# A change to a kernel

A Trainium2 kernel in Tile for eight cores. Each change is traced through the code before it is run; then its result is given, and at the end why.

## The inputs

From the reference program:

~~~python
D_MODEL = 2048
BATCH = 1
SEQ = 256
DEPTH = 1
GRID_W = 64
CTX_LEN = 256
MIX_WIDTH = D_MODEL
RWKV_WIDTH = D_MODEL // 2
RWKV_HEAD = 64
RWKV_HEADS = RWKV_WIDTH // RWKV_HEAD
W_LORA = 64
A_LORA = 64
G_LORA = 128
GMLP_WIDTH = MIX_WIDTH - RWKV_WIDTH
GMLP_GROUPS = 16
GMLP_GROUP = GMLP_WIDTH // GMLP_GROUPS
CHUNK = 128
D_FF = 5632
N_MOD = 9
RWKV_IN = 3 * RWKV_WIDTH + W_LORA + A_LORA + G_LORA
IN_WIDTH = RWKV_IN + 2 * GMLP_WIDTH
RWKV_SPLITS = (RWKV_WIDTH, 2 * RWKV_WIDTH, 3 * RWKV_WIDTH,
               3 * RWKV_WIDTH + W_LORA, 3 * RWKV_WIDTH + W_LORA + A_LORA)
ALPHA = (2.0 * DEPTH) ** 0.25
BETA = (8.0 * DEPTH) ** -0.25
LN_EPS = 1e-5
GN_EPS = 64e-5
kernel_name = "hymba_rwkv7_gmlp_macaron_deepnorm_dit"
_first_inputs = setup_float32
_narrow_inputs = setup_float32
~~~

The reference program's inputs, by name, type and shape, before any split over the cores:

~~~text
x: bfloat16 [1, 256, 2048]
c: bfloat16 [1, 2048]
ctx: bfloat16 [1, 256, 2048]
c_ctx: bfloat16 [2048]
w_ada: bfloat16 [1, 2048, 18432]
b_ada: bfloat16 [1, 18432]
ln_g: bfloat16 [1, 3, 2048]
ln_b: bfloat16 [1, 3, 2048]
ffn_a_wi: bfloat16 [1, 2048, 11264]
ffn_a_wo: bfloat16 [1, 5632, 2048]
ffn_b_wi: bfloat16 [1, 2048, 11264]
ffn_b_wo: bfloat16 [1, 5632, 2048]
w_in: bfloat16 [1, 2048, 5376]
mu_shift: bfloat16 [1, 3328]
w0: bfloat16 [1, 2, 1024]
w_up: bfloat16 [1, 2, 64, 1024]
a0: bfloat16 [1, 2, 1024]
a_up: bfloat16 [1, 2, 64, 1024]
g_up: bfloat16 [1, 128, 1024]
k_k: bfloat16 [1, 1024]
k_a: bfloat16 [1, 1024]
r_k: bfloat16 [1, 16, 64]
gn_g: bfloat16 [1, 1024]
gn_b: bfloat16 [1, 1024]
gm_ln_g: bfloat16 [1, 1024]
gm_ln_b: bfloat16 [1, 1024]
gm_ws: bfloat16 [1, 16, 128, 128]
gm_bs: bfloat16 [1, 16, 128]
w_out: bfloat16 [1, 2048, 2048]
~~~

## The kernel

This version passes the check below.

~~~python
import ml_dtypes
import numpy as np
import concourse.bass as bass
from concourse import mybir
OP = mybir.AluOpType
AF = mybir.ActivationFunctionType
BF = mybir.dt.bfloat16
F32 = mybir.dt.float32
RG = [list(range(8))]
ALPHA = 2.0 ** 0.25
LN_EPS = 1e-5
GN_EPS = 64e-5
LOGW = -0.5 * float(np.exp(-0.5))
GELU_C = 0.7978845608028654
D = 2048
FF = 704
T = 256
def input_shard_spec():
    return {}
def _consts():
    p = np.arange(128)
    ident = np.eye(128)
    block = (p[:, None] // 64 == p[None, :] // 64) * 1.0
    a = p % 64
    j = np.arange(64)
    pre = (a[:, None] < j[None, :]) * 1.0
    post = (a[:, None] > j[None, :]) * 1.0
    eq = (a[:, None] == j[None, :]) * 1.0
    masks = [np.concatenate([pre, post], 1), np.concatenate([pre + eq, post + eq], 1)]
    lv = []
    for s in range(6):
        same = (a[:, None] >> (s + 1)) == (j[None, :] >> (s + 1))
        up_p = ((a[:, None] >> s) & 1) == 1
        up_j = ((j[None, :] >> s) & 1) == 1
        lv.append((same & up_p & ~up_j, same & ~up_p & up_j))
    for low, upp in lv:
        masks.append(np.concatenate([low, upp], 1) * 1.0)
    masks.append(np.concatenate([lv[0][1], lv[0][0]], 1) * 1.0)
    cls = [(p % 4 == q) for q in range(4)] + [(p % 2 == 0), (p % 2 == 1)]
    cls = np.stack(cls, 1) * 1.0
    sel = np.zeros((128, 128))
    sel[0, :64] = 1
    sel[1, 64:] = 1
    arr = np.concatenate([ident, block, eq, cls, np.zeros((128, 2)), sel, ident - block / 64], 1)
    return arr.astype(ml_dtypes.bfloat16), np.concatenate(masks, 1).astype(ml_dtypes.bfloat16)
def kernel(tc, ins, outs):
    nc = tc.nc
    V, S, G, PE = nc.vector, nc.scalar, nc.gpsimd, nc.tensor
    psp = nc.sync.partition_id()
    pact = nc.scalar.partition_id()
    pdve = nc.vector.partition_id()
    SYNC = mybir.DependencyInfo(mybir.DependencyClass.Sync, mybir.DependencyReason.DATA)
    ET = mybir.EngineType
    with tc.sbuf_pool(name="sb", bufs=1) as pool, tc.psum_pool(name="ps", bufs=1) as pp, \
            tc.manual_schedule(engines={ET.PE, ET.DVE, ET.Activation}):
        def st(name, shape, dt=BF, tag=None, bufs=None):
            kw = {}
            if tag:
                kw["tag"] = tag
            if bufs:
                kw["bufs"] = bufs
            return pool.tile(shape, dt, name=name, **kw)
        cnt = [0]
        def ps(tag, bufs, shape=(128, 512), dt=F32):
            cnt[0] += 1
            return pp.tile(list(shape), dt, name=f"ps{cnt[0]}", tag=tag, bufs=bufs)
        def pf():
            return ps("ffn", 2)
        def pd():
            return ps("dn", 2)
        def p1(dt=F32, n=512):
            return ps("s1", 4, (128, n), dt)
        def mm(out, lhsT, rhs, start, stop):
            PE.matmul(out, lhsT, rhs, start=start, stop=stop, skip_group_check=True)
        def tt(eng, out, a, b, op):
            eng.tensor_tensor(out, a, b, op=op)
        def after(a, b):
            tc.add_manual_dep(a.ins, b.ins.name, SYNC, reason="order")
        def xchg(out, in_, stream=None, **kw):
            with tc.collective(replica_groups=RG, shared_outs=[out], sems=1, stream=stream) as cc:
                (recv,) = cc.sems
                inc = cc.remote_dma_broadcast_einops(out, in_, remote_sem=recv, **kw)
                cc.wait_inc(recv, inc, acquire=[out])
                return cc.last_trigger
        def xchg2(outs_, in_, compute, **kw):
            with tc.collective(replica_groups=RG, shared_outs=outs_, sems=2) as cc:
                incs = []
                for half in range(2):
                    yield from compute(half)
                    incs.append(cc.remote_dma_broadcast_einops(outs_[half], in_(half), remote_sem=cc.sems[half], **kw))
                for half in range(2):
                    cc.wait_inc(cc.sems[half], incs[half], acquire=[outs_[half]])
        def run(g, label=None):
            for x in g:
                if label is not None and x == label:
                    return
        def weave(main, filler, every=1, label=None):
            n = 0
            for x in main:
                if label is not None and x == label:
                    return
                n += 1
                if n % every == 0:
                    next(filler, None)
        recent = []
        depth = [2]
        def ld(out, in_):
            i = nc.sync.dma_start(out=out, in_=in_)
            if len(recent) >= depth[0]:
                after(i, recent[-depth[0]])
            recent.append(i)
            return i
        carr, marr = _consts()
        NCC = carr.shape[1]
        cdram = nc.inline_tensor(carr, name="kconsts")
        mdram = nc.inline_tensor(marr, name="kmasks")
        cst = st("cst", [128, NCC])
        S.dma_start(out=cst[:], in_=cdram[:, :])
        ident = cst[:, 0:128]
        block = cst[:, 128:256]
        i64 = cst[:, 256:320]
        cls = cst[:, 320:326]
        sel2 = cst[0:2, 328:456]
        center = cst[:, 456:584]
        cT = st("cT", [128, 2, 16])
        S.dma_start(out=cT[:, 0, :], in_=ins["c"][0].rearrange("(p k) -> p k", k=16))
        S.dma_start(out=cT[:, 1, :], in_=ins["c_ctx"].rearrange("(p k) -> p k", k=16))
        wada_v = ins["w_ada"][0].rearrange("(p k) n -> p k n", k=16)
        wada = {}
        def load_wada(j):
            ts_ = []
            for kh in range(2):
                if j < 5:
                    t = st(f"wada{j}{kh}", [128, 8, 256], tag="wada", bufs=4)
                else:
                    t = st(f"wada{j}{kh}", [128, 8, 256], tag=f"w{'gu'[j % 2]}{(j - 5) // 2}{kh}")
                ld(t[:], wada_v[:, kh * 8:kh * 8 + 8, bass.ds(psp * 256 + j * 2048, 256)])
                ts_.append(t)
            wada[j] = ts_
        xin = {}
        def load_x(s):
            xin[s] = st(f"in_{s}", [128, 2, D], tag="in", bufs=2)
            for b in range(2):
                ld(xin[s][:, b], ins[s][0][b * 128:b * 128 + 128, :])
        bada = st("bada", [18, 128])
        bview = ins["b_ada"][0].rearrange("(j n) -> j n", j=9)
        for i in range(2):
            S.dma_start(out=bada[i * 9:i * 9 + 9, :], in_=bview[:, bass.ds(pact * 256 + i * 128, 128)])
        load_wada(0)
        load_wada(1)
        load_x("x")
        def load_wi(nm, grps):
            wi = ins[f"ffn_{nm}_wi"][0].rearrange("(k p) n -> p k n", p=128)
            w = {}
            for grp in grps:
                for kh in range(2):
                    ks = slice(kh * 8, kh * 8 + 8)
                    if grp < 2:
                        for q, off in (("g", 0), ("u", 5632)):
                            w[q, grp, kh] = st(f"w{q}{nm}{grp}{kh}", [128, 8, 256], tag=f"w{q}{grp}{kh}")
                            ld(w[q, grp, kh][:], wi[:, ks, bass.ds(psp * FF + off + grp * 256, 256)])
                    else:
                        t = st(f"wt{nm}{kh}", [128, 8, 384], tag=f"wt{kh}")
                        ld(t[:, :, 0:192], wi[:, ks, bass.ds(psp * FF + 512, 192)])
                        ld(t[:, :, 192:256], wi[:, ks, bass.ds(psp * FF + 5632 + 640, 64)])
                        ld(t[:, :, 256:384], wi[:, ks, bass.ds(psp * FF + 5632 + 512, 128)])
                        w["t", kh] = t
            return w
        def load_wo(nm):
            wo = ins[f"ffn_{nm}_wo"][0]
            o = []
            for kt in range(6):
                t = st(f"wo{nm}{kt}", [128, D], tag=f"wo{kt}")
                n = 128 if kt < 5 else 64
                if n == 64:
                    G.memset(t[64:128, :], 0.0)
                ld(t[0:n, :], wo[bass.ds(psp * FF + kt * 128, n), :])
                o.append(t)
            return o
        wA = load_wi("a", (0,))
        winv = ins["w_in"][0].rearrange("(k p) n -> p k n", p=128)
        win = {}
        def load_win(nm):
            off = {"wag": 3072, "k": 1024, "v": 2048, "r": 0, "u": 3328, "v2": 4352}[nm]
            if nm == "wag":
                win[nm] = st("win_wag", [128, 16, 256], tag="in", bufs=2)
                for kh in range(2):
                    ks = slice(kh * 8, kh * 8 + 8)
                    ld(win[nm][:, ks], winv[:, ks, off:off + 256])
            elif nm in ("u", "v2"):
                if "uv" not in win:
                    win["uv"] = st("win_uv", [128, 16, 256], tag="in", bufs=2)
                o = 0 if nm == "u" else 128
                win[nm] = win["uv"][:, :, o:o + 128]
                for kh in range(2):
                    ks = slice(kh * 8, kh * 8 + 8)
                    ld(win[nm][:, ks], winv[:, ks, bass.ds(psp * 128 + off, 128)])
            else:
                win[nm] = st(f"win_{nm}", [128, 16, 128], tag="wada", bufs=4)
                for kh in range(2):
                    ks = slice(kh * 8, kh * 8 + 8)
                    ld(win[nm][:, ks], winv[:, ks, bass.ds(psp * 128 + off, 128)])
        smask = st("smask", [128, 4, 64])
        G.memset(smask[:], 1.0)
        G.memset(smask[:, :, 0:1], 0.0)
        onesb = st("onesb", [128, 128])
        G.memset(onesb[:], 1.0 / D)
        epsc = st("epsc", [128, 2], F32)
        G.memset(epsc[:, 0:1], LN_EPS / ALPHA ** 2)
        G.memset(epsc[:, 1:2], GN_EPS)
        epg = st("epg", [128, 1], F32)
        G.memset(epg[:], 4.0 * LN_EPS)
        bT_ps = ps("s1", 4, (128, 18), BF)
        PE.transpose(bT_ps[:], bada[:], ident[0:18, 0:18])
        bT = st("bT", [128, 18], F32)
        V.tensor_copy(bT[:], bT_ps[:])
        prT = st("prT", [128, 160], F32)
        hb = st("hb", [128, 4], F32)
        kac = st("kac", [128, 2], F32)
        def params():
            prT_ps = ps("s1", 4, (128, 160), BF)
            PE.transpose(prT_ps[:, 0:64], prm[:], ident[0:64, 0:64])
            PE.transpose(prT_ps[:, 64:160], lnp[:], ident[0:96, 0:96])
            V.tensor_copy(prT[:], prT_ps[:])
            V.tensor_scalar_mul(hb[:], prT[:, 35:39], 0.5)
            V.tensor_scalar_mul(kac[:, 0:1], col(40), 0.5)
            V.tensor_scalar(kac[:, 1:2], col(40), -0.5, 1.0, op0=OP.mult, op1=OP.add)
        def col(r):
            return prT[:, r:r + 1]
        def lng(l):
            return prT[:, 64 + l * 16:64 + l * 16 + 16]
        def lnb(l):
            return prT[:, 112 + l * 16:112 + l * 16 + 16]
        cth = st("cth", [128, 32], F32)
        S.activation(cth[:], cT[:].rearrange("p a k -> p (a k)"), AF.Tanh, scale=0.5)
        cs1 = st("cs1", [128, 32], F32)
        V.scalar_tensor_tensor(cs1[:], cth[:], 1.0, cT[:].rearrange("p a k -> p (a k)"), op0=OP.add, op1=OP.mult)
        csb = st("csb", [128, 2, 16])
        V.tensor_scalar_mul(csb[:].rearrange("p a k -> p (a k)"), cs1[:], 0.5)
        prm = st("prm", [64, 128])
        G.memset(prm[:], 0.0)
        def prow(r0, ap):
            S.dma_start(out=prm[r0:r0 + ap.shape[0], :], in_=ap)
        mu3 = ins["mu_shift"][0][0:3072].rearrange("(m n) -> m n", m=3)
        prow(30, mu3[:, bass.ds(pact * 128, 128)])
        prow(33, ins["mu_shift"][0][3072:3328].rearrange("(m n) -> m n", m=2))
        prow(35, ins["w0"][0][:, bass.ds(pact * 128, 128)])
        prow(37, ins["a0"][0][:, bass.ds(pact * 128, 128)])
        for r, nm in ((39, "k_k"), (40, "k_a"), (42, "gn_g"), (43, "gn_b"), (18, "gm_ln_g"), (19, "gm_ln_b")):
            prow(r, ins[nm][0:1, bass.ds(pact * 128, 128)])
        prow(41, ins["r_k"].rearrange("a h n -> a (h n)")[:, bass.ds(pact * 128, 128)])
        lnp = st("lnp", [96, 128])
        for n, nm in enumerate(("ln_g", "ln_b")):
            S.dma_start(out=lnp[n * 48:n * 48 + 48, :], in_=ins[nm][0].rearrange("l (k p) -> (l k) p", p=128))
        modF = st("modF", [128, 9, 2, 16], F32)
        def do_mods(js, behind=None, late=False):
            n = len(js)
            own = st(f"mo{js[0]}", [128, n, 2, 2], F32)
            for jj, j in enumerate(js):
                pm = p1()
                for i in range(2):
                    for k in range(16):
                        mm(pm[:, i * 2:i * 2 + 2], wada[j][k // 8][:, k % 8, i * 128:i * 128 + 128], csb[:, :, k], k == 0, k == 15)
                bj = bT[:].rearrange("p (i j) -> p i j", j=9)[:, :, j:j + 1]
                i_ = V.tensor_tensor(own[:, jj], pm[:, 0:4].rearrange("p (i s) -> p i s", s=2), bj.broadcast_to([128, 2, 2]), op=OP.add)
                if behind is not None:
                    after(i_, behind)
                if j % 3 == 1:
                    V.tensor_scalar_add(own[:, jj], own[:, jj], 1.0)
            al = st(f"ma{js[0]}", [128, 8, n, 2, 2], F32)
            xchg(al[:], own[:], stream="mods", repeat="R p j i s -> S p R j i s")
            if late:
                return lambda: spread(js, al)
            spread(js, al)
        def spread(js, al):
            for jj, j in enumerate(js):
                for i in range(2):
                    V.tensor_copy(modF[:, j].rearrange("p s (r i) -> p s r i", i=2)[:, :, :, i],
                                  al[:, :, jj, i, :].rearrange("p r s -> p s r"))
        xT = {}
        xres = {}
        def do_transposes(s):
            xT[s] = st(f"xT_{s}", [128, 16, T], tag=f"h_{s}")
            for k in range(0, 16, 2):
                pt = ps("s1", 4, (128, 2, T), BF)
                for kk in range(2):
                    for b in range(2):
                        PE.transpose(pt[:, kk, b * 128:b * 128 + 128], xin[s][:, b, (k + kk) * 128:(k + kk + 1) * 128], ident)
                if k % 4 == 0:
                    V.tensor_copy(xT[s][:, k:k + 2, :], pt[:])
                else:
                    S.copy(xT[s][:, k:k + 2, :], pt[:])
            xres[s] = st(f"xres_{s}", [128, 16, 32], tag=f"xres_{s}")
            V.tensor_copy(xres[s][:], xT[s][:, :, bass.ds(pdve * 32, 32)])
        def modulate0(s):
            si = 0 if s == "x" else 1
            for k in range(16):
                V.tensor_scalar(xT[s][:, k, :], xT[s][:, k, :], modF[:, 1, si, k:k + 1],
                                modF[:, 0, si, k:k + 1], op0=OP.mult, op1=OP.add)
            return lambda k: xT[s][:, k, :].rearrange("p (r t) -> p r t", t=32)
        def silu_mul(nm, f, pq, n):
            a = st(f"act_{nm}{f}", [128, T], tag=f"act{f}", bufs=2 if f < 2 else 1)
            th = st(f"th_{nm}{f}", [128, T], F32, tag="th", bufs=2)
            up = pq[:, 256:512] if n == 128 else pq[64:128, 0:256]
            if n < 128:
                G.memset(a[n:128, :], 0.0)
            S.activation(th[0:n], pq[0:n, 0:256], AF.Tanh, scale=0.5)
            V.scalar_tensor_tensor(th[0:n], th[0:n], 1.0, pq[0:n, 0:256], op0=OP.add, op1=OP.mult)
            tt(V, a[0:n], th[0:n], up, OP.mult)
            return a
        def r3(ap):
            return ap.rearrange("p (r t) -> p r t", t=32)
        def up_pair(w, h, nm, grp, acts):
            pqs = [pf(), pf()]
            for kh in range(2):
                for f in range(2):
                    for half, q in enumerate("gu"):
                        for k in range(8):
                            if k == 4:
                                yield
                            mm(r3(pqs[f][:, half * 256:half * 256 + 256]), w[q, grp, kh][:, k, f * 128:f * 128 + 128],
                               h(kh * 8 + k), kh == 0 and k == 0 and half == 0, kh == 1 and k == 7)
                        yield
                    if kh == 1:
                        acts.append(silu_mul(nm, grp * 2 + f, pqs[f], 128))
            yield "pair"
        def up_last(w, h, nm, acts):
            pq = pf()
            for half in range(2):
                for k in range(16):
                    mm(r3(pq[:, half * 256:half * 256 + 256]), w["t", k // 8][:, k % 8, half * 256:half * 256 + 128], h(k), k == 0, k == 15)
                    if k % 4 == 3:
                        yield
            acts.append(silu_mul(nm, 4, pq, 128))
            pq = pf()
            for k in range(16):
                mm(r3(pq[:, 0:256]), w["t", k // 8][:, k % 8, 128:256], h(k), k == 0, k == 15)
                if k % 4 == 3:
                    yield
            acts.append(silu_mul(nm, 5, pq, 64))
            yield
        def up(w, h, nm, acts):
            yield from up_pair(w, h, nm, 0, acts)
            yield from up_pair(w, h, nm, 1, acts)
            yield from up_last(w, h, nm, acts)
        def down(o, acts, gate, nm, hs, got):
            part = st(f"part_{nm}", [128, 2, 8, 8, 32], tag=f"h_{hs}")
            got += [st(f"got_{nm}{half}", [128, 8, 8, 32], tag=f"got{half}") for half in range(2)]
            def compute(half):
                for d2 in range(4):
                    pq = pd() if d2 % 2 else pf()
                    for q in range(2):
                        dt_ = half * 8 + d2 * 2 + q
                        n = len(acts)
                        for kt in range(n):
                            mm(pq[:, q * 256:q * 256 + 256], o[kt][:, dt_ * 128:dt_ * 128 + 128], acts[kt][:], kt == 0, kt == n - 1)
                    for q in range(2):
                        dt_ = half * 8 + d2 * 2 + q
                        dst = part[:, half, :, d2 * 2 + q, :]
                        src = r3(pq[:, q * 256:q * 256 + 256])
                        if q == 0:
                            S.activation(dst, src, AF.Copy, scale=gate[:, dt_:dt_ + 1])
                        else:
                            V.tensor_scalar_mul(dst, src, gate[:, dt_:dt_ + 1])
                    yield
            yield from xchg2([g[:] for g in got], lambda half: part[:, half], compute, rearrange="R p S d t -> S p R d t")
        last_gate = [None]
        def gates(m, si, f, nm):
            gt = st(f"gt_{nm}", [128, 16], F32)
            last_gate[0] = V.tensor_scalar_mul(gt[:], modF[:, 3 * m + 2, si, :], f / ALPHA)
            return gt
        def bt_(ap, n=16):
            return ap.unsqueeze(2).broadcast_to([128, n, 32])
        def bm_(ap, n=16):
            return ap.unsqueeze(1).broadcast_to([128, n, 32])
        def lnorm(got, res, nm, out):
            y = st(f"y_{nm}", [128, 16, 32], F32, tag="m_lw")
            yb = st(f"yb_{nm}", [128, 16, 2, 32], tag="m_ex")
            stp = p1()
            for half in range(2):
                hs = slice(half * 8, half * 8 + 8)
                pq = p1()
                for r in range(8):
                    mm(pq[:, 0:256], ident, got[half][:, r].rearrange("p d t -> p (d t)"), r == 0, r == 7)
                tt(V, y[:, hs], r3(pq[:, 0:256]), res[:, hs], OP.add)
                S.activation(yb[:, hs, 1, :], y[:, hs], AF.Square)
                V.tensor_copy(yb[:, hs, 0, :], y[:, hs])
                yield
            for k in range(16):
                mm(stp[:, 0:64], onesb[:], yb[:, k].rearrange("p a t -> p (a t)"), k == 0, k == 15)
            yield
            sm = st(f"sm_{nm}", [128, 4, 32], F32, tag="sm")
            V.tensor_copy(sm[:, 0], stp[:, 0:32])
            tt(V, sm[:, 2], sm[:, 0], sm[:, 0], OP.mult)
            tt(V, sm[:, 1], stp[:, 32:64], sm[:, 2], OP.subtract)
            S.activation(sm[:, 2], sm[:, 1], AF.Ln, bias=epsc[:, 0:1])
            S.activation(sm[:, 3], sm[:, 2], AF.Exp, scale=-0.5)
            for half in range(2):
                hs = slice(half * 8, half * 8 + 8)
                tt(V, y[:, hs], y[:, hs], bm_(sm[:, 0], 8), OP.subtract)
                if half == 1:
                    yield
            for half in range(2):
                hs = slice(half * 8, half * 8 + 8)
                tt(V, y[:, hs], y[:, hs], bm_(sm[:, 3], 8), OP.mult)
                out.append(y[:, hs])
                yield
        def affine_coef(l, si, nm, m):
            ab = st(f"ab_{nm}", [128, 2, 16], F32)
            tt(V, ab[:, 0], lng(l), modF[:, 3 * m + 1, si, :], OP.mult)
            tt(V, ab[:, 1], lnb(l), modF[:, 3 * m + 1, si, :], OP.mult)
            tt(V, ab[:, 1], ab[:, 1], modF[:, 3 * m, si, :], OP.add)
            return ab
        def ln_next(got, res, nm0, ab, hs_, nm, out):
            own = st(f"ho_{nm}", [128, 16, 32], tag="ho")
            tm = st(f"tm_{nm}", [128, 16, 32], F32, tag="m_cf")
            h = st(f"h_{nm}", [128, 2, 8, 8, 32], tag=f"h_{hs_}")
            zs = []
            ln = lnorm(got, res, nm0, zs)
            def compute(half):
                for _ in ln:
                    yield
                    if len(zs) > half:
                        break
                hs = slice(half * 8, half * 8 + 8)
                tt(V, tm[:, hs], zs[half], bt_(ab[:, 0, hs], 8), OP.mult)
                tt(V, own[:, hs], tm[:, hs], bt_(ab[:, 1, hs], 8), OP.add)
                yield
            yield from xchg2([h[:, 0], h[:, 1]], lambda half: own[:, half * 8:half * 8 + 8], compute, repeat="R p d t -> S p R d t")
            out["z"] = zs
            out["h"] = lambda k: h[:, k // 8, :, k % 8, :]
            yield
        def residual(z, l, nm):
            res = st(f"res_{nm}", [128, 16, 32], F32, tag="resx")
            for half in range(2):
                hs = slice(half * 8, half * 8 + 8)
                tt(G, res[:, hs], z[half], bt_(lng(l)[:, hs], 8), OP.mult)
            tt(G, res[:], res[:], bt_(lnb(l)), OP.add)
            return res
        diag = {}
        def make_diag(nm, row, kinds):
            t = st(f"dg_{nm}_{len(kinds)}", [128, 5, 128], tag=f"dg_{nm}")
            om = st(f"om_{nm}_{len(kinds)}", [128, len(kinds) + 1], F32)
            V.tensor_scalar(om[:, 0:1], col(row), -1.0, 1.0, op0=OP.mult, op1=OP.add)
            for n, q in enumerate(kinds):
                tt(V, om[:, n + 1:n + 2], col(row), cls[:, q:q + 1], OP.mult)
            for n in range(len(kinds) + 1):
                G.tensor_scalar(t[:, n, :], ident, om[:, n:n + 1], None, op0=OP.mult)
            return t
        rows = {"r": 30, "k": 31, "v": 32, "wa": 33, "g": 34}
        diags = {}
        def diags_x():
            for nm in ("wa", "k", "v", "r", "g"):
                diags[nm, "x"] = make_diag(nm, rows[nm], (0, 1, 2, 3))
        def diags_ctx():
            for nm in ("wa", "k", "v"):
                diags[nm, "ctx"] = make_diag(nm, rows[nm], (4, 5))
        do_mods((0, 1))
        do_transposes("x")
        params()
        diags_x()
        hx0 = modulate0("x")
        depth[0] = 3
        wA.update(load_wi("a", (1,)))
        load_x("ctx")
        wA.update(load_wi("a", (2,)))
        load_wada(2)
        woA = load_wo("a")
        load_wada(3)
        load_wada(4)
        ax, ac, gotx, gotc = [], [], [], []
        upx, upc = up(wA, hx0, "ax", ax), None
        run(upx, "pair")
        do_transposes("ctx")
        run(upx, "pair")
        hc0 = modulate0("ctx")
        run(upx)
        do_mods((2,))
        upc = up(wA, hc0, "ac", ac)
        run(upc, "pair")
        run(down(woA, ax, gates(0, 0, 0.25, "ax"), "ax", "x", gotx))
        do_mods((3, 4), last_gate[0])
        depth[0] = 2
        mks = st("mks", [128, 9, 2, 64])
        ld(mks[:].rearrange("p m d j -> p (m d j)"), mdram[:, :])
        def mask(i, n):
            return mks[:, i].unsqueeze(2).broadcast_to([128, 2, n, 64])
        wup = st("wup", [128, 2, 128])
        aup = st("aup", [128, 2, 128])
        gup = st("gup", [128, 128])
        G.memset(wup[:], 0.0)
        G.memset(aup[:], 0.0)
        ld(wup[0:64], ins["w_up"][0].rearrange("d l n -> l d n")[:, :, bass.ds(psp * 128, 128)])
        ld(aup[64:128], ins["a_up"][0].rearrange("d l n -> l d n")[:, :, bass.ds(psp * 128, 128)])
        ld(gup[:], ins["g_up"][0][:, bass.ds(psp * 128, 128)])
        for nm in ("wag", "k", "v", "r", "u", "v2"):
            load_win(nm)
        depth[0] = 1
        for j in (5, 6, 7, 8):
            load_wada(j)
        wsn = st("wsn", [128, 2, 128])
        ld(wsn[:], ins["gm_ws"][0].rearrange("g p q -> p g q")[:, bass.ds(psp * 2, 2), :])
        bs2 = st("bs2", [2, 128])
        ld(bs2[:], ins["gm_bs"][0][bass.ds(psp * 2, 2), :])
        ab1x = affine_coef(0, 0, "1x", 1)
        ab1c = affine_coef(0, 1, "1c", 1)
        for _ in range(10):
            next(upc)
        LX = {}
        weave(ln_next(gotx, xres["x"], "ax", ab1x, "x", "1x", LX), upc)
        run(upc)
        run(upc)
        h1x = LX["h"]
        def proj(h, nm):
            pq = pd()
            w = win["wag" if nm in ("wa", "g") else nm]
            off = 128 if nm == "g" else 0
            for k in range(16):
                mm(r3(pq[:, 0:256]), w[:, k, off:off + 128], h(k), k == 0, k == 15)
            return pq
        def pad_of(pq, nm, s):
            if s == "x":
                pad = st(f"pad_{nm}{s}", [128, 6, 66], tag="pad", bufs=3)
                G.memset(pad[:], 0.0)
                S.copy(pad[:, 1:5, 1:65], pq[:, 0:256].rearrange("p (r c) -> p r c", c=64))
                return [pad[:, 1:5, 1:65], pad[:, 1:5, 0:64], pad[:, 1:5, 2:66], pad[:, 0:4, 1:65], pad[:, 2:6, 1:65]]
            pad = st(f"pad_{nm}{s}", [128, 258], tag="pad", bufs=3)
            G.memset(pad[:], 0.0)
            S.copy(pad[:, 1:257], pq[:, 0:256])
            return [pad[:, 1:257], pad[:, 0:256], pad[:, 2:258]]
        def shift(views, nm, s):
            o = p1()
            dg = diags[nm, s]
            for n, v in enumerate(views):
                dst = o[:, 0:256].rearrange("p (r c) -> p r c", c=64) if s == "x" else o[:, 0:256]
                mm(dst, dg[:, n, :], v, n == 0, n == len(views) - 1)
            return o[:, 0:256]
        def bc2(ap):
            return ap.unsqueeze(1).broadcast_to([128, 2, T])
        def fl(t):
            return t.rearrange("p d t -> p (d t)")
        def prep(h, s, R):
            isx = s == "x"
            wk = lambda nm, shape, dt=F32: st(f"{nm}_{s}", shape, dt, tag=f"m_{nm}")
            keep = lambda nm, shape, dt=BF: st(f"{nm}_{s}", shape, dt, tag=f"k_{nm}_{s if nm in ('GT', 'H', 'eL') else ''}")
            pq = proj(h, "wa")
            va = pad_of(pq, "wa", s)
            yield
            pq = proj(h, "k")
            vk = pad_of(pq, "k", s)
            wa = shift(va, "wa", s)
            twa = wk("twa", [128, T], BF)
            S.activation(twa[0:64], wa[0:64], AF.Tanh)
            V.tensor_copy(twa[64:128], wa[64:128])
            yield
            pq = proj(h, "v")
            vv = pad_of(pq, "v", s)
            zw = p1()
            za = p1()
            for d in range(2):
                mm(zw[:, d * 256:d * 256 + 256], wup[:, d, :], twa[:], True, True)
                mm(za[:, d * 256:d * 256 + 256], aup[:, d, :], twa[:], True, True)
            k_ps = shift(vk, "k", s)
            kk = wk("kk", [128, T])
            V.tensor_scalar_mul(kk[:], k_ps, col(39))
            xk = wk("xk", [128, T], BF)
            S.copy(xk[:], k_ps)
            sq = wk("sq", [128, T], BF)
            S.activation(sq[:], kk[:], AF.Square)
            lw = wk("lw", [128, 2, T])
            ic = wk("ic", [128, 2, T])
            for d in range(2):
                S.activation(lw[:, d, :], zw[:, d * 256:d * 256 + 256], AF.Tanh, bias=hb[:, d:d + 1], scale=0.5)
            for d in range(2):
                S.activation(ic[:, d, :], za[:, d * 256:d * 256 + 256], AF.Tanh, bias=hb[:, 2 + d:3 + d], scale=0.5)
            yield
            ss = p1()
            mm(ss[:, 0:256], block, sq[:], True, True)
            nr = wk("nr", [128, T])
            V.tensor_scalar_max(nr[:], ss[:, 0:256], 1e-24)
            S.activation(nr[:], nr[:], AF.Ln)
            S.activation(nr[:], nr[:], AF.Exp, scale=-0.5)
            v_ps = shift(vv, "v", s)
            xv = keep("xv", [128, T])
            S.copy(xv[:], v_ps)
            V.tensor_scalar(fl(lw[:]), fl(lw[:]), 1.0, LOGW, op0=OP.add, op1=OP.mult)
            yield "A"
            cf = wk("cf", [128, 2, T])
            ex = wk("ex", [128, 2, T])
            sm1 = smask[:].rearrange("p a b -> p (a b)")
            eL = keep("eL", [128, 2, 4], F32)
            R["eL"] = eL
            en = wk("en", [128, 2, T], BF)
            exb = wk("exb", [128, 2, T], BF)
            V.tensor_tensor_scan(cf[:, 0, :], sm1, lw[:, 0, :], 0.0, OP.mult, OP.add)
            tt(V, ex[:, 0, :], cf[:, 0, :], lw[:, 0, :], OP.subtract)
            S.activation(en[:, 0, :], cf[:, 0, :], AF.Exp, scale=-1.0)
            S.activation(exb[:, 0, :], ex[:, 0, :], AF.Exp)
            V.tensor_tensor_scan(cf[:, 1, :], sm1, lw[:, 1, :], 0.0, OP.mult, OP.add)
            S.activation(eL[:], cf[:].rearrange("p d (c l) -> p d c l", l=64)[:, :, :, 63], AF.Exp)
            c1 = cf[:, 1, :].rearrange("p (c l) -> p c l", l=64)
            tt(V, ex[:, 1, :].rearrange("p (c l) -> p c l", l=64), c1[:, :, 63:64].broadcast_to([128, 4, 64]), c1, OP.subtract)
            tt(V, cf[:, 1, :], ex[:, 1, :], lw[:, 1, :], OP.add)
            S.activation(exb[:, 1, :], ex[:, 1, :], AF.Exp)
            S.activation(en[:, 1, :], cf[:, 1, :], AF.Exp, scale=-1.0)
            yield
            icn = wk("icn", [128, 2, T], BF)
            kdf = wk("kdf", [128, 2, T], BF)
            kkb = wk("kkb", [128, T], BF)
            tt(V, kkb[:], kk[:], nr[:], OP.mult)
            V.tensor_scalar(fl(icn[:]), fl(ic[:]), -0.5, -0.5, op0=OP.mult, op1=OP.add)
            tt(V, icn[:], bc2(kkb[:]), icn[:], OP.mult)
            Ap = keep("Ap", [128, 2, T])
            tt(V, Ap[:], bc2(kkb[:]), exb[:], OP.mult)
            Bn = keep("Bn", [128, 2, T])
            tt(V, fl(Bn[:]), fl(icn[:]), fl(en[:]), OP.mult)
            yield
            V.tensor_scalar(fl(kdf[:]), fl(ic[:]), kac[:, 0:1], kac[:, 1:2], op0=OP.mult, op1=OP.add)
            tt(V, kdf[:], kdf[:], bc2(xk[:]), OP.mult)
            Kt = keep("Kt", [128, 2, T])
            tt(V, fl(Kt[:]), fl(kdf[:]), fl(en[:]), OP.mult)
            yield "B"
            def transposed():
                pt = ps("s1", 4, (128, 4, 128), BF)
                for d in range(2):
                    for b in range(2):
                        PE.transpose(pt[:, d * 2 + b, :], Ap[:, d, b * 128:b * 128 + 128], ident)
                for hh in range(2):
                    S.copy(RHS[:, :, hh, :, 64:128], pt[:, :, hh * 64:hh * 64 + 64].rearrange("p (d b) k -> p d b k", d=2))
                yield
                pt = ps("s1", 4, (128, 8, 128), BF)
                for d in range(2):
                    for b in range(2):
                        PE.transpose(pt[:, d * 2 + b, :], Bn[:, d, b * 128:b * 128 + 128], ident)
                        PE.transpose(pt[:, 4 + d * 2 + b, :], Kt[:, d, b * 128:b * 128 + 128], ident)
                S.copy(Bt[:].rearrange("p d b k -> p (d b) k"), pt[:, 0:4, :])
                S.copy(Ktt[:].rearrange("p d b k -> p (d b) k"), pt[:, 4:8, :])
                yield
            RHS = keep("RHS", [128, 2, 2, 2, 128])
            Vt = keep("Vt", [128, 2, 128])
            Bt = keep("Bt", [128, 2, 2, 128])
            Ktt = keep("Ktt", [128, 2, 2, 128])
            if isx:
                pr = proj(h, "r")
                vr = pad_of(pr, "r", s)
                yield
                pg = proj(h, "g")
                vg = pad_of(pg, "g", s)
                r_ps = shift(vr, "r", s)
                xr = wk("xr", [128, T], BF)
                S.copy(xr[:], r_ps)
                ei = wk("ei", [128, 2, T], BF)
                S.activation(fl(ei[:]), fl(cf[:]), AF.Exp)
                yield
                g_ps = shift(vg, "g", s)
                sg = wk("sg", [128, T])
                S.activation(sg[:], g_ps, AF.Tanh, scale=0.5)
                sgb = wk("sgb", [128, T], BF)
                V.tensor_scalar(sgb[:], sg[:], 0.5, 0.5, op0=OP.mult, op1=OP.add)
                Rt = keep("Rt", [128, 2, T])
                tt(V, Rt[:], bc2(xr[:]), ei[:], OP.mult)
                yield
                gp = pd()
                mm(gp[:, 0:256], gup[:], sgb[:], True, True)
                R["g"] = keep("gg", [128, T])
                S.copy(R["g"][:], gp[:, 0:256])
                rb = st("rb", [128, T], F32, tag="m_sg")
                tt(G, rb[:], kdf[:, 0, :], kdf[:, 1, :], OP.add)
                rbb = wk("rbb", [128, T], BF)
                V.tensor_scalar_mul(xr[:], xr[:], col(41))
                tt(G, rbb[:], rb[:], xr[:], OP.mult)
                yield "C"
            else:
                yield "C"
            def bonus():
                bp = p1()
                mm(bp[:, 0:256], block, rbb[:], True, True)
                c2 = keep("c2", [128, T])
                tt(V, c2[:], bp[:, 0:256], xv[:], OP.mult)
                V.tensor_scalar_add(c2[:], c2[:], col(43))
                tt(V, c2[:], c2[:], R["g"][:], OP.mult)
                V.tensor_scalar_mul(R["g"][:], R["g"][:], col(42))
                R["c2"] = c2
            def prods(types):
                banks = []
                for hh in range(2):
                    bk = p1()
                    hs = slice(hh * 64, hh * 64 + 64)
                    for ti, (l, r) in enumerate(types):
                        for d in range(2):
                            for b in range(2):
                                c0 = ti * 256 + (d * 2 + b) * 64
                                for cp in range(2):
                                    t0 = b * 128 + cp * 64
                                    mm(bk[cp * 64:cp * 64 + 64, c0:c0 + 64], l[hs, d, t0:t0 + 64], r[hs, d, t0:t0 + 64], True, True)
                    banks.append(bk)
                return banks
            NT = wk("NT", [128, 2, 2, 2, 64], BF)
            LkT = wk("LkT", [128, 2, 2, 2, 64], BF)
            X = wk("X0", [128, 2, 2, 2, 64], BF)
            Q = wk("Q0", [128, 2, 2, 2, 64], BF)
            i64b = i64.unsqueeze(1).broadcast_to([128, 8, 64])
            v8 = lambda t: t.rearrange("p d h b j -> p (d h b) j")
            v1 = lambda t: t.rearrange("p d h b j -> p (d h b j)")
            q4 = lambda ap: ap.rearrange("p (d b j) -> p d b j", d=2, b=2)
            bk = prods([(Ap, Bn), (Bn, Ap)])
            for hh in range(2):
                tt(V, NT[:, :, hh], q4(bk[hh][:, 256:512]), mask(0, 2), OP.mult)
                tt(V, X[:, :, hh], q4(bk[hh][:, 0:256]), mask(2, 2), OP.mult)
            tt(V, v8(X[:]), v8(X[:]), i64b, OP.add)
            for hh in range(2):
                tt(V, Q[:, :, hh], q4(bk[hh][:, 256:512]), mask(8, 2), OP.mult)
            tt(V, v8(Q[:]), v8(Q[:]), i64b, OP.add)
            yield "D"
            def rest():
                bk = prods([(Kt, Ap), (Bn, Rt)] if isx else [(Kt, Ap)])
                for hh in range(2):
                    tt(V, LkT[:, :, hh], q4(bk[hh][:, 0:256]), mask(0, 2), OP.mult)
                    if isx:
                        tt(V, ArbT[:, :, hh], q4(bk[hh][:, 256:512]), mask(1, 2), OP.mult)
                yield
                yield from transposed()
                pt = ps("s1", 4, (128, 2, 128))
                for b in range(2):
                    mm(pt[:, b, :], xv[:, b * 128:b * 128 + 128], center, True, True)
                S.copy(Vt[:], pt[:])
                yield
                if isx:
                    bk = prods([(Kt, Rt)])
                    for hh in range(2):
                        tt(V, ArkT[:, :, hh], q4(bk[hh][:, 0:256]), mask(1, 2), OP.mult)
                    yield
                lv_ps = p1()
                each(lv_ps, u8(LkT), lambda u: Vt[:, u % 2, hsl(u)])
                S.copy(RHS[:].rearrange("p d h b k -> p (d h b) k")[:, :, 0:64], lv_ps[:].rearrange("p (u k) -> p u k", k=64))
                yield
                if isx:
                    bonus()
                    yield
            if isx:
                ArbT = keep("ArbT", [128, 2, 2, 2, 64])
                ArkT = keep("ArkT", [128, 2, 2, 2, 64])
            cps = [(cp, slice(cp * 64, cp * 64 + 64)) for cp in range(2)]
            def each(out_ps, l, r, w=64, start=True):
                for u in range(8):
                    for cp, c in cps:
                        mm(out_ps[c, u * w:u * w + w], l(u)[c], r(u)[c], start, True)
            u8 = lambda t: (lambda u: t[:, u // 4, (u // 2) % 2, u % 2, :])
            hsl = lambda u: slice(((u // 2) % 2) * 64, ((u // 2) % 2) * 64 + 64)
            more = rest()
            QT = wk("QT", [128, 2, 2, 2, 64], BF)
            f1 = lambda t: t.rearrange("p h b j -> p (h b j)")
            f2 = lambda t: t.rearrange("p h b j -> p (h b) j")
            Xd = [X[:, d] for d in range(2)]
            Qd = [Q[:, d] for d in range(2)]
            def quad(out_ps, off, l, r, start):
                for u in range(4):
                    for cp, c in cps:
                        mm(out_ps[c, off + u * 64:off + u * 64 + 64], l[c, u // 2, u % 2, :], r[c, u // 2, u % 2, :], start, True)
            for s_ in range(1, 6):
                m1s = []
                for d in range(2):
                    m1p = p1()
                    quad(m1p, 0, NT[:, d], Xd[d], True)
                    M1 = st(f"M1_{s}{s_}{d}", [128, 2, 2, 64], tag=f"M1{d}")
                    tt(V, f2(M1[:]), m1p[:, 0:256].rearrange("p (u j) -> p u j", j=64),
                       mks[:, 2 + s_, d:d + 1, :].broadcast_to([128, 4, 64]), OP.mult)
                    m1s.append(M1)
                next(more, None)
                yield
                for d in range(2):
                    M1 = m1s[d][:]
                    xq = p1()
                    for cp, c in cps:
                        mm(xq[c, 0:256], i64[c], f1(Qd[d][c]), True, False)
                    quad(xq, 0, M1, Qd[d], False)
                    if s_ < 5:
                        Qn = st(f"Q{s_}_{s}{d}", [128, 2, 2, 64], tag=f"Q{d}", bufs=2)[:]
                        quad(xq, 256, Qd[d], M1, True)
                        Xn = st(f"X{s_}_{s}{d}", [128, 2, 2, 64], tag=f"X{d}", bufs=2)[:]
                        tt(V, f1(Xn), xq[:, 256:512], f1(Xd[d]), OP.add)
                        Xd[d] = Xn
                    else:
                        Qn = QT[:, d]
                    S.copy(f1(Qn), xq[:, 0:256])
                    Qd[d] = Qn
                yield
            run(more)
            Q = QT
            yield "E"
            RH = RHS[:].rearrange("p d h b k -> p (d h b) k")
            WZ = keep("WZ", [128, 8, 128])
            for half in range(2):
                wp = p1()
                for u4 in range(4):
                    u = half * 4 + u4
                    for cp, c in cps:
                        mm(wp[c, u4 * 128:u4 * 128 + 128], u8(Q)(u)[c], RH[c, u, :], True, True)
                (V.tensor_copy if half else S.copy)(WZ[:, half * 4:half * 4 + 4, :].rearrange("p u k -> p (u k)"), wp[:])
            yield
            GT = keep("GT", [128, 2, 4, 64])
            H = keep("H", [128, 2, 2, 2, 64])
            for cp, c in cps:
                gp_ = p1()
                for u in range(8):
                    d, b = u // 4, u % 2
                    db, hs = d * 2 + b, hsl(u)
                    mm(gp_[hs, db * 64:db * 64 + 64], WZ[c, u, 64:128], Bt[c, d, b, hs], True, True)
                    mm(gp_[hs, 256 + db * 64:256 + db * 64 + 64], Bt[c, d, b, hs], WZ[c, u, 0:64], True, False)
                    mm(gp_[hs, 256 + db * 64:256 + db * 64 + 64], Ktt[c, d, b, hs], Vt[c, b, hs], False, True)
                tt(V, GT[:, cp], gp_[:, 0:256].rearrange("p (u k) -> p u k", k=64), i64.unsqueeze(1).broadcast_to([128, 4, 64]), OP.add)
                ev = eL[:].rearrange("p d (b c) -> p d b c", c=2)[:, :, :, cp:cp + 1]
                for d in range(2):
                    tt(V, H[:, cp, d], gp_[:, 256 + d * 128:256 + d * 128 + 128].rearrange("p (u k) -> p u k", k=64),
                       ev[:, d].broadcast_to([128, 2, 64]), OP.mult)
            R["GT"], R["H"] = GT, H
            yield "F"
            if isx:
                PT = Rt[:].rearrange("p d (b c t) -> p d b c t", c=2, t=64)
                YB = keep("YB", [128, 2, 2, 64], F32)
                for cp, c in cps:
                    bk_ = p1()
                    for u in range(8):
                        db, hs = (u // 4) * 2 + u % 2, hsl(u)
                        mm(bk_[hs, db * 64:db * 64 + 64], WZ[c, u, 64:128], u8(ArbT)(u)[c], True, True)
                    for hh in range(2):
                        hs = slice(hh * 64, hh * 64 + 64)
                        for b in range(2):
                            o = bk_[hs, 256 + b * 64:256 + b * 64 + 64]
                            for d in range(2):
                                u = d * 4 + hh * 2 + b
                                mm(o, WZ[c, u, 0:64], u8(ArbT)(u)[c], d == 0, False)
                                mm(o, Vt[c, b, hs], u8(ArkT)(u)[c], False, d == 1)
                    for d in range(2):
                        tt(V, PT[:, d, :, cp, :], bk_[:, d * 128:d * 128 + 128].rearrange("p (b t) -> p b t", t=64),
                           Rt[:, d, :].rearrange("p (b c t) -> p b c t", c=2, t=64)[:, :, cp, :], OP.add)
                    V.tensor_copy(YB[:, :, cp, :], bk_[:, 256:384].rearrange("p (b t) -> p b t", t=64))
                R["PT"], R["YB"] = PT, YB
            yield
        def gelu2(nm, src):
            x = st(f"gx_{nm}", [128, T], F32, tag="m_kk")
            S.copy(x[:], src)
            q = st(f"gq_{nm}", [128, T], F32, tag="m_nr")
            S.activation(q[:], src, AF.Square)
            V.tensor_scalar(q[:], q[:], 0.044715, 1.0, op0=OP.mult, op1=OP.add)
            tt(V, q[:], q[:], x[:], OP.mult)
            S.activation(q[:], q[:], AF.Tanh, scale=GELU_C)
            o = st(f"go_{nm}", [128, T])
            V.scalar_tensor_tensor(o[:], q[:], 1.0, x[:], op0=OP.add, op1=OP.mult)
            return o
        gel = {}
        def gm_proj():
            pqs = []
            for nm in ("v2", "u"):
                pq = pd()
                for k in range(16):
                    mm(r3(pq[:, 0:256]), win[nm][:, k, :], h1x(k), k == 0, k == 15)
                    if k % 4 == 3:
                        yield
                pqs.append((nm, pq))
            for nm, pq in pqs:
                gel[nm] = gelu2(nm, pq[:, 0:256])
                yield
        mix1 = st("mix1", [128, T])
        def gm_mix():
            gcp = p1()
            mm(gcp[:, 0:256], center, gel["v2"][:], True, True)
            yield
            gsq = st("gsq", [128, T], tag="m_sq")
            S.activation(gsq[:], gcp[:, 0:256], AF.Square)
            yield
            gvp = p1()
            mm(gvp[:, 0:256], block, gsq[:], True, True)
            grs = st("grs", [128, T], F32, tag="m_nr")
            S.activation(grs[:], gvp[:, 0:256], AF.Ln, bias=epg[:], scale=1.0 / 64)
            S.activation(grs[:], grs[:], AF.Exp, scale=-0.5)
            gz = st("gz", [128, T], F32, tag="m_kk")
            tt(V, gz[:], gcp[:, 0:256], grs[:], OP.mult)
            gzb = st("gzb", [128, T], tag="go_v2")
            V.tensor_scalar(gzb[:], gz[:], col(18), col(19), op0=OP.mult, op1=OP.add)
            yield
            pt = ps("s1", 4, (128, 4, 128), BF)
            for g_ in range(2):
                PE.transpose(pt[:, g_, :], wsn[:, g_, :], ident)
                PE.transpose(pt[:, 2 + g_, :], gzb[:, g_ * 128:g_ * 128 + 128], ident)
            wsT = st("wsT", [128, 4, 128], tag="xres_x")
            V.tensor_copy(wsT[:], pt[:])
            yield
            mxp = p1()
            mm(mxp[:, 0:256].rearrange("p (b q) -> p b q", b=2), sel2, bs2[:].unsqueeze(1).broadcast_to([2, 2, 128]), True, False)
            for b in range(2):
                for g_ in range(2):
                    gs = slice(g_ * 64, g_ * 64 + 64)
                    mm(mxp[gs, b * 128:b * 128 + 128], wsT[:, 2 + b, gs], wsT[:, g_, :], False, True)
            V.scalar_tensor_tensor(mix1[:], mxp[:, 0:256], 0.5, gel["u"][:], op0=OP.mult, op1=OP.mult)
        Rx, Rc, LC = {}, {}, {}
        px = prep(h1x, "x", Rx)
        run(px, "A")
        diags_ctx()
        weave(down(woA, ac, gates(0, 1, 0.25, "ac"), "ac", "ctx", gotc), px)
        run(px, "C")
        gp = gm_proj()
        weave(ln_next(gotc, xres["ctx"], "ac", ab1c, "ctx", "1c", LC), gp)
        run(gp)
        run(px, "D")
        m5 = do_mods((5,), late=True)
        m6 = do_mods((6, 7, 8), late=True)
        wout = {}
        for n in range(2):
            wout[n] = st(f"wout{n}", [128, D], tag="wada", bufs=4)
            ld(wout[n][:], ins["w_out"][0][bass.ds(psp * 128 + n * 1024, 128), :])
        depth[0] = 2
        wB = load_wi("b", (0, 1, 2))
        woB = load_wo("b")
        pc = prep(LC["h"], "ctx", Rc)
        weave(pc, px, 1, "A")
        gm = gm_mix()
        weave(px, gm)
        run(pc, "C")
        run(gm)
        run(pc, "D")
        m5()
        m6()
        x1 = residual(LX["z"], 0, "1x")
        run(pc)
        M = {}
        def step(d, chunk, R, nm):
            b, cp = chunk // 2, chunk % 2
            new = st(f"M_{nm}{d}{chunk}", [128, 64])
            if M.get(d) is None:
                V.tensor_copy(new[:], R["H"][:, cp, d, b, :])
            else:
                sp_ = p1()
                for hh in range(2):
                    hs = slice(hh * 64, hh * 64 + 64)
                    mm(sp_[hs, 0:64], R["GT"][hs, cp, d * 2 + b, :], M[d][hs, :], True, True)
                V.scalar_tensor_tensor(new[:], sp_[:, 0:64], R["eL"][:, d, chunk:chunk + 1], R["H"][:, cp, d, b, :],
                                       op0=OP.mult, op1=OP.add)
            M[d] = new
        for i in range(4):
            for d in range(2):
                step(d, i if d == 0 else 3 - i, Rc, "c")
        M0 = {}
        for i in range(4):
            for d in range(2):
                ch = i if d == 0 else 3 - i
                M0[d, ch] = M[d]
                if i < 3:
                    step(d, ch, Rx, "x")
        yp = p1()
        for ch in range(4):
            b, cp = ch // 2, ch % 2
            for hh in range(2):
                hs = slice(hh * 64, hh * 64 + 64)
                for d in range(2):
                    mm(yp[hs, ch * 64:ch * 64 + 64], M0[d, ch][hs, :], Rx["PT"][hs, d, b, cp, :], d == 0, d == 1)
        yy = st("yy", [128, T], F32, tag="m_kk")
        tt(V, yy[:], yp[:, 0:256], Rx["YB"][:].rearrange("p b c t -> p (b c t)"), OP.add)
        yyb = st("yyb", [128, T], tag="m_sq")
        S.activation(yyb[:], yy[:], AF.Square)
        gs_ = p1()
        mm(gs_[:, 0:256], block, yyb[:], True, True)
        gr = st("gr", [128, T], F32, tag="m_nr")
        S.activation(gr[:], gs_[:, 0:256], AF.Ln, bias=epsc[:, 1:2], scale=1.0 / 64)
        S.activation(gr[:], gr[:], AF.Exp, scale=-0.5)
        tt(V, yy[:], yy[:], Rx["g"][:], OP.mult)
        tt(V, yy[:], yy[:], gr[:], OP.mult)
        mix0 = st("mix0", [128, T])
        tt(V, mix0[:], yy[:], Rx["c2"][:], OP.add)
        goto, L2 = [], {}
        ab2 = affine_coef(1, 0, "2x", 2)
        run(down([wout[1], wout[0]], [mix1, mix0], gates(1, 0, 1.0, "wo"), "wo", "x", goto))
        run(ln_next(goto, x1, "wo", ab2, "x", "2x", L2))
        h2 = L2["h"]
        ab, gotb, z3 = [], [], []
        run(up(wB, h2, "bx", ab))
        x2 = residual(L2["z"], 1, "2x")
        run(down(woB, ab, gates(2, 0, 0.25, "bx"), "bx", "x", gotb))
        run(lnorm(gotb, x2, "bx", z3))
        ob = st("ob", [128, 16, 32], tag="ho")
        tm = st("tm3", [128, 16, 32], F32, tag="m_cf")
        for half in range(2):
            hs = slice(half * 8, half * 8 + 8)
            tt(V, tm[:, hs], z3[half], bt_(lng(2)[:, hs], 8), OP.mult)
            tt(V, ob[:, hs], tm[:, hs], bt_(lnb(2)[:, hs], 8), OP.add)
        pt = ps("s1", 4, (128, 4, 128), BF)
        for q in range(4):
            for i in range(4):
                PE.transpose(pt[q * 32:q * 32 + 32, i, :], ob[:, q * 4 + i, :], ident)
        fin = st("fin", [128, 512], tag="k_Ap_")
        V.tensor_copy(fin[:], pt[:].rearrange("p i c -> p (i c)"))
        fall = st("fall", [128, 8, 512], tag="in", bufs=2)
        xchg(fall[:], fin[:], repeat="R p c -> S p R c")
        ov = outs[0][0].rearrange("(r t) (q c) -> q t r c", t=32, c=512)
        for q in range(4):
            (nc.sync if q % 2 == 0 else nc.scalar).dma_start(out=ov[q], in_=fall[q * 32:q * 32 + 32])
~~~

## The check

Each version is built for the chip and then run in the instruction-level simulator with its race detector on. The run must end, and the outputs must be finite and agree with the reference within bounds. A version can fail by a data race, a semaphore race, a deadlock, NaN or inf, wrong values, a read of memory that it has not written, or a refusal by the build. The simulator fills memory that was never written with NaN and refuses most reads of bytes that still belong to an earlier tile. Tile gives a tile its slot at its first write; tiles of one tag take their slots in the order in which the code first writes them, while other ready work may be reordered; a deadlock over slots is found when the kernel is built.

## Change 1, to the kernel above

~~~diff
--- before.py
+++ after.py
@@ -94,6 +94,11 @@
             for x in g:
                 if label is not None and x == label:
                     return
+        def until(g, label):
+            for x in g:
+                if x == label:
+                    return
+                yield
         def weave(main, filler, every=1, label=None):
             n = 0
             for x in main:
@@ -457,9 +462,9 @@
                 diags[nm, "ctx"] = make_diag(nm, rows[nm], (4, 5))
         do_mods((0, 1))
         do_transposes("x")
+        hx0 = modulate0("x")
         params()
         diags_x()
-        hx0 = modulate0("x")
         depth[0] = 3
         wA.update(load_wi("a", (1,)))
         load_x("ctx")
@@ -581,7 +586,7 @@
             S.activation(nr[:], nr[:], AF.Ln)
             S.activation(nr[:], nr[:], AF.Exp, scale=-0.5)
             v_ps = shift(vv, "v", s)
-            xv = keep("xv", [128, T])
+            xv = st(f"xv_{s}", [128, T], tag="k_xv", bufs=2)
             S.copy(xv[:], v_ps)
             V.tensor_scalar(fl(lw[:]), fl(lw[:]), 1.0, LOGW, op0=OP.add, op1=OP.mult)
             yield "A"
@@ -655,7 +660,7 @@
                 g_ps = shift(vg, "g", s)
                 sg = wk("sg", [128, T])
                 S.activation(sg[:], g_ps, AF.Tanh, scale=0.5)
-                sgb = wk("sgb", [128, T], BF)
+                sgb = st("sgb", [128, T], tag="m_twa")
                 V.tensor_scalar(sgb[:], sg[:], 0.5, 0.5, op0=OP.mult, op1=OP.add)
                 Rt = keep("Rt", [128, 2, T])
                 tt(V, Rt[:], bc2(xr[:]), ei[:], OP.mult)
@@ -897,7 +902,9 @@
         px = prep(h1x, "x", Rx)
         run(px, "A")
         diags_ctx()
-        weave(down(woA, ac, gates(0, 1, 0.25, "ac"), "ac", "ctx", gotc), px)
+        xb = until(px, "B")
+        weave(down(woA, ac, gates(0, 1, 0.25, "ac"), "ac", "ctx", gotc), xb)
+        run(xb)
         run(px, "C")
         gp = gm_proj()
         weave(ln_next(gotc, xres["ctx"], "ac", ab1c, "ctx", "1c", LC), gp)
@@ -913,11 +920,14 @@
         wB = load_wi("b", (0, 1, 2))
         woB = load_wo("b")
         pc = prep(LC["h"], "ctx", Rc)
-        weave(pc, px, 1, "A")
+        ca = until(pc, "A")
+        weave(ca, px, 1)
+        run(ca)
         gm = gm_mix()
-        weave(px, gm)
+        weave(until(px, "E"), gm)
         run(pc, "C")
         run(gm)
+        run(px)
         run(pc, "D")
         m5()
         m6()
~~~

### Trace

1. The diff, hunk by hunk.
 - `until(g, label)`: a new generator that passes yields on and ends at the label.
 - `hx0 = modulate0("x")` moves ahead of `params()` and `diags_x()`: DVE order only.
 - `xv` gets tag `k_xv` with `bufs=2` instead of `k_xv_` with 1.
 - `sgb` moves from tag `m_sgb` to `m_twa`.
 - `weave(down(...ac...), px)` becomes a weave over `until(px, "B")`, then `run(xb)`.
 - `weave(pc, px, 1, "A")` becomes a weave over `until(pc, "A")`; `weave(px, gm)` now ends at "E"; a `run(px)` comes after `run(gm)`. These touch every `m_*` and `k_*` tag that x, ctx and `gm_mix` share.

2. `until` itself. Returning from a `for` loop over `g` does not close `g`, because `px` and `pc` still hold it. After "B" a further `run(xb)` finds an exhausted generator and does nothing, so no label is eaten twice.

3. The moved `modulate0`. It reads `xT["x"]` and `modF`, written by `do_transposes("x")` and `spread` ahead of it. `params` fills `prT`, which `modulate0` does not read; `diags_x` still follows `params`. Nothing is read early.

4. How far did `px` get in the passing version? `down` yields 4 times per half, 8 in all. After "A", `prep` for x yields: the scan stage, the Ap/Bn stage, "B", after `proj(h, "r")`, after `ei`, after `Rt`, "C", "D". That is exactly 8, so the weave passed "C". The following `run(px, "C")` never met "C" and drained `px` to its end. There the later `run(px, "D")`, the filler `px` and `weave(px, gm)` were all empty.

5. In the new version `xb` gives two plain yields, and its third `next` meets "B" and stops. `run(px, "C")` then stops at "C" and `run(px, "D")` at "D". So the later weaves now carry real work, and the order among x, ctx and `gm_mix` is new.

6. `sgb` on `m_twa`, one slot, 512 B: the order is `twa_x`, `sgb`, `twa_ctx`. `twa_x` is last read by the `zw`/`za` matmuls before "A". `sgb` is last read by `mm(gp[:, 0:256], gup[:], sgb[:], True, True)` before "C", and `pc` starts after that. Shape and dtype match. The 512 B saved pays for the second `xv` slot.

7. `xv`: `xv_ctx` is written before `pc`'s "A", while x still needs its own for `Vt` and `bonus()`. Two slots hold both, so this reuse is settled by `bufs=2`.

8. `weave(ca, px, 1)`: `pc` yields three times before "A". The three steps of `px` are the s_=1 M1 half, the s_=1 Q/X half, and the s_=2 M1 half. The last resumption of `ca` runs to "A", so `nr_ctx`, `kk_ctx`, `lw_ctx` and `ic_ctx` are written. At "A", `pc` has written `V.tensor_scalar_max(nr[:], ss[:, 0:256], 1e-24)` and both activations on `nr`. The reader `tt(V, kkb[:], kk[:], nr[:], OP.mult)` sits after "A" and one further yield, so it is not yet issued.

9. `weave(until(px, "E"), gm)`: from s_=2's second half to s_=5's second half there are 1 + 2 + 2 + 2 = 7 yields before "E", so `gm` is advanced 7 times. The first `next` issues `gcp`, the second `gsq`, the third `gvp`, `grs`, `gz` and `gzb`.
 - `gsq` uses `m_sq`; `sq_ctx` was read by the `ss` matmul before "A". Free.
 - `gcp` keeps one of four `s1` banks across steps of `px`. Three stay free, and no stretch of `px` leaves more than two unread at once, so a free-pool allocator copes.

10. Does `grs` find a slot? `grs = st("grs", [128, T], F32, tag="m_nr")`, and the pool has `bufs=1`, so `m_nr` has one slot. Its holder is `nr_ctx` (tag `m_nr` through `wk`). That tile is released only after its last reader, `kkb` of ctx. `kkb` is issued by `run(pc, "C")`, which stands after this weave. So the ACT instruction writing `grs` waits for a DVE instruction that comes later in the code.

11. Can `kkb` nevertheless go first? The kernel opens `tc.manual_schedule(engines={ET.PE, ET.DVE, ET.Activation})`, which by its name and use keeps these three in code order. On DVE, `tt(V, gz[:], gcp[:, 0:256], grs[:], OP.mult)` is ahead of `kkb`, and it reads `grs`. The Trainium skill gives the VectorE queue as strict FIFO (PSUM page), so once issued in that order nothing overtakes. The chain closes: `grs` waits for the `nr_ctx` release, the release waits for `kkb`, `kkb` stands behind `gz` on DVE, `gz` waits for `grs`.

12. `gz` has the same trouble on its own: it takes tag `m_kk`, one slot, held by `kk_ctx`. `kk_ctx` is also read by `kkb`, and `gz` precedes `kkb` on the same engine. In the passing order `run(pc, "C")` came before any step of `gm`, so both tiles were free by then.

13. The rest, briefly. `run(pc, "C")` writes `Ap`, `Bn` and `Kt` of ctx after x's last reads in `rest()`, drained by `run(more)` before "E". `run(px)` precedes ctx's writes of RHS, Bt, Ktt, Vt, QT and WZ, which come after "D" of `pc`. NT, X0 and Q0 are free too. These reuses are sound.

14. Weighing. The `m_nr` and `m_kk` waits form a cycle that does not depend on timing, and slots are assigned when the kernel is built, so it is met before any simulated value. The only escape would be a scheduler that moves `kkb` ahead of `gz` despite the manual schedule. The forecast is a slot deadlock found by the build.

Verdict before the run: it deadlocks (chance of passing: 4 in 100).

### Result

The version deadlocked.

~~~text
concourse.bass_interp.DeadlockException: Deadlock detected!
Tile grs_2393 (needed by I-2394, InstActivation from kernel.py::880) is waiting for a slot of tag 'm_nr' of pool 'sb' (bufs=1); all of that tag's slots are held by nr_ctx_2251.
Tile ps109_2422 (needed by I-2423, InstMatmult from kernel.py::74) is waiting for a slot of tag 's1' of pool 'ps' (bufs=4); all of that tag's slots are held by ps100_2308, ps106_2391, ps107_2400, ps108_2411.
If the tiles on a line above must be live at the same time, raise bufs= for their tag or give some of them another tag.
Core 0, ins I-2395, InstActivation from kernel.py::881 deadlocked waiting for instruction I-2394, InstActivation from kernel.py::880 to complete in instruction I-2395
Core 0, ins I-2397, InstTensorTensor from kernel.py::76 deadlocked waiting for instruction I-2395, InstActivation from kernel.py::881 to complete in instruction I-2397
Core 0, ins I-2399, InstTensorScalarPtr from kernel.py::885 deadlocked waiting for instruction I-2397, InstTensorTensor from kernel.py::76 to complete in instruction I-2399
Core 0, ins I-2410, InstTensorTensor from kernel.py::76 deadlocked waiting for instruction I-2399, InstTensorScalarPtr from kernel.py::885 to start in instruction I-2410
Core 0, ins I-2421, InstTensorTensor from kernel.py::76 deadlocked waiting for instruction I-2410, InstTensorTensor from kernel.py::76 to start in instruction I-2421
Core 0, ins I-2424, InstMatmult from kernel.py::74 deadlocked waiting for instruction I-2423, InstMatmult from kernel.py::74 to start in instruction I-2424
Core 0, ins I-2425, InstTensorCopy from kernel.py::731 deadlocked waiting for instruction I-2423, InstMatmult from kernel.py::74 to complete in instruction I-2425
Core 0, ins I-2425, InstTensorCopy from kernel.py::731 deadlocked waiting for instruction I-2424, InstMatmult from kernel.py::74 to complete in instruction I-2425
[cut]
~~~

## Trying a fix

Steps 10 to 12 found it: `grs_2393` (I-2394) waits for `m_nr`, held by `nr_ctx_2251`; `gz` (I-2397) would meet `kk_ctx` on `m_kk`. The `s1` line follows from it. The repair needs two 1,024 B slots without ctx holders: `m_sg` and `m_ei`, idle after "C".

~~~diff
--- before.py
+++ after.py
@@ -877,8 +877,8 @@
             gvp = p1()
             mm(gvp[:, 0:256], block, gsq[:], True, True)
-            grs = st("grs", [128, T], F32, tag="m_nr")
+            grs = st("grs", [128, T], F32, tag="m_sg")
             S.activation(grs[:], gvp[:, 0:256], AF.Ln, bias=epg[:], scale=1.0 / 64)
             S.activation(grs[:], grs[:], AF.Exp, scale=-0.5)
-            gz = st("gz", [128, T], F32, tag="m_kk")
+            gz = st("gz", [128, T], F32, tag="m_ei")
             tt(V, gz[:], gcp[:, 0:256], grs[:], OP.mult)
             gzb = st("gzb", [128, T], tag="go_v2")
~~~

`rb` and `ei` are last read before x's "C", and ctx writes neither tag, so `grs` and `gz` no longer wait for `kkb`. Both slots already hold 1,024 B per partition, so space is unchanged. `gcp` and `gvp` then free their banks and `ps109` gets one. The remaining risk is a reuse in the new order after "E" that the first deadlock hid; the traced holders all release in time. Chance of passing: 86 in 100.

The patched version passed the check.

The run confirms that the deadlock is gone and that no second fault shows in the simulator; the patched version was not run on a chip. The patch cures the fault and keeps every weave of the change. It adds only waits for the last readers of `rb` and `ei`, which the code issues before "C". The two tag moves were tested together, so neither is proven alone. A second slot for each old tag, untested, would cost 2,048 B more per partition.

## Why change 1 failed

A tile keeps its slot until its last reader, and the engines named in `manual_schedule` follow code order; the message shows the second in its waits for an earlier instruction "to start". Before the change `px` was already exhausted, so the weave was empty and `run(pc, "C")` preceded `run(gm)`.

The build stops while the instructions are being ordered, so no program exists and nothing reaches a chip.

The trace in hindsight. Steps 9 to 12 hold and decided it. Step 4 recounts correctly: eight yields of `down`, eight of `px` up to "D". Step 11 took code order from the name `manual_schedule`; the message's waits "to start" now support it. Step 12's `m_kk` conflict is real in the code but not named in the message, since `gz` already waits for I-2395. The patched version moves both tiles at once, so its pass does not show that conflict separately.

To carry over. When interleaved generators are reordered under a fixed engine order, list for every tag whose slots are all held the last reader of the tile that must give way to the next one. Check that this reader does not wait for the new tile, either through its own operands or by standing on its engine behind an instruction that needs the new tile, directly or through others.
